# Reordering the meta-token routing, the output projection and the first token tile's routing across the tensor, scalar and vector engines

A Trainium2 kernel in raw Bass, reviewed for correctness before it was run.

## The reference

~~~python
import jax, jax.numpy as jnp
from jax import lax
import numpy as np
D_MODEL = 1024
BATCH = 1
SEQ = 512
DEPTH = 2
CHUNK = 64
N_META = 16
BLOCK_Q = 128
EPS = 1e-6
SB_HEADS = 8
SB_HEAD_DIM = D_MODEL // 16
SB_WIDTH = SB_HEADS * SB_HEAD_DIM
CONV_CH = D_MODEL // 2
CONV_K = 3
IN_COLS = 3 * SB_WIDTH + 3 * CONV_CH
POOL_WINDOWS = (2, 4, 8, 16)
POOL_CH = D_MODEL // len(POOL_WINDOWS)
PEER_HEADS = 8
PEER_NKEYS = 128
PEER_N = PEER_NKEYS * PEER_NKEYS
PEER_TOPK = 16
PEER_HALF = 128
PEER_TOKEN_BLOCK = 128
N_EVEN = (DEPTH + 1) // 2
N_ODD = DEPTH // 2
kernel_name = 'hybrid_stickbreak_conv_pool_peer_encoder'
def rms_norm(x, g):
    xf = x.astype(jnp.float32)
    y = xf * lax.rsqrt(jnp.mean(xf * xf, axis=-1, keepdims=True) + EPS)
    return (y * g.astype(jnp.float32)).astype(x.dtype)
def stick_breaking_attention(q, k, v):
    b, h, lp, dh = q.shape
    nb = lp // BLOCK_Q
    scale = dh ** -0.5
    kf = k.astype(jnp.float32)
    vf = v.astype(jnp.float32)
    qb = q.astype(jnp.float32).reshape(b, h, nb, BLOCK_Q, dh).transpose(2, 0, 1, 3, 4)
    key_pos = jnp.arange(lp)
    def one_block(args):
        q_blk, blk = args
        z = jnp.einsum('bhqd,bhkd->bhqk', q_blk, kf) * scale
        q_pos = blk * BLOCK_Q + jnp.arange(BLOCK_Q)
        causal = key_pos[None, :] < q_pos[:, None]
        log_keep = jnp.where(causal, jax.nn.log_sigmoid(-z), 0.0)
        later = lax.cumsum(log_keep, axis=3, reverse=True) - log_keep
        w = jnp.where(causal, jnp.exp(jax.nn.log_sigmoid(z) + later), 0.0)
        return jnp.einsum('bhqk,bhkd->bhqd', w, vf)
    out = lax.map(one_block, (qb, jnp.arange(nb)))
    return out.transpose(1, 2, 0, 3, 4).reshape(b, h, lp, dh).astype(v.dtype)
def causal_short_conv(u, w):
    lp = u.shape[1]
    up = jnp.pad(u, ((0, 0), (CONV_K - 1, 0), (0, 0)))
    y = w[0] * up[:, 0:lp]
    for i in range(1, CONV_K):
        y = y + w[i] * up[:, i:i + lp]
    return y
def even_layer(x, norm_g, w_in, q_g, k_g, conv_w, w_out):
    b, lp, _ = x.shape
    h = rms_norm(x, norm_g)
    proj = h @ w_in
    cuts = [SB_WIDTH, 2 * SB_WIDTH, 3 * SB_WIDTH, 3 * SB_WIDTH + CONV_CH, 3 * SB_WIDTH + 2 * CONV_CH]
    q, k, v, gate_b, gate_c, u = jnp.split(proj, cuts, axis=-1)
    q = rms_norm(q.reshape(b, lp, SB_HEADS, SB_HEAD_DIM), q_g).transpose(0, 2, 1, 3)
    k = rms_norm(k.reshape(b, lp, SB_HEADS, SB_HEAD_DIM), k_g).transpose(0, 2, 1, 3)
    v = v.reshape(b, lp, SB_HEADS, SB_HEAD_DIM).transpose(0, 2, 1, 3)
    att = stick_breaking_attention(q, k, v).transpose(0, 2, 1, 3).reshape(b, lp, SB_WIDTH)
    conv = gate_b * causal_short_conv(gate_c * u, conv_w)
    return jnp.concatenate([att, conv], axis=-1) @ w_out
def odd_layer(x, norm_g, pool_w, pool_scale):
    b, lp, _ = x.shape
    hf = rms_norm(x, norm_g).astype(jnp.float32)
    csum = jnp.pad(jnp.cumsum(hf, axis=1), ((0, 0), (1, 0), (0, 0)))
    count = jnp.arange(1, lp + 1).astype(jnp.float32)
    diffs = []
    for g, w in enumerate(POOL_WINDOWS):
        sl = slice(g * POOL_CH, (g + 1) * POOL_CH)
        c = csum[:, :, sl]
        lo = jnp.pad(c, ((0, 0), (w - 1, 0), (0, 0)))[:, :lp]
        mean = (c[:, 1:] - lo) / jnp.minimum(count, float(w))[None, :, None]
        diffs.append(mean - hf[:, :, sl])
    d = jnp.stack(diffs, axis=2)
    y = jnp.einsum('blgc,gce->blge', d, pool_w.astype(jnp.float32)).reshape(b, lp, D_MODEL)
    return (y * pool_scale.astype(jnp.float32)).astype(x.dtype)
def peer_ffn(x, norm_g, w_query, sub_keys, expert_u, expert_v):
    b, lp, d = x.shape
    h = rms_norm(x, norm_g).reshape(-1, PEER_TOKEN_BLOCK, d)
    keys = sub_keys.astype(jnp.float32)
    def one_block(hb):
        t = hb.shape[0]
        q = (hb @ w_query).astype(jnp.float32).reshape(t, PEER_HEADS, 2, PEER_HALF)
        s = jnp.einsum('thpc,phkc->thpk', q, keys)
        sv, si = lax.top_k(s, PEER_TOPK)
        cand = (sv[:, :, 0, :, None] + sv[:, :, 1, None, :]).reshape(t, PEER_HEADS, PEER_TOPK * PEER_TOPK)
        cand_idx = (si[:, :, 0, :, None] * PEER_NKEYS + si[:, :, 1, None, :]).reshape(t, PEER_HEADS, PEER_TOPK * PEER_TOPK)
        top_s, top_pos = lax.top_k(cand, PEER_TOPK)
        idx = jnp.take_along_axis(cand_idx, top_pos, axis=-1).reshape(t, PEER_HEADS * PEER_TOPK)
        gate = jax.nn.softmax(top_s, axis=-1).reshape(t, PEER_HEADS * PEER_TOPK)
        u = expert_u[idx]
        act = jax.nn.gelu(jnp.einsum('tnd,td->tn', u, hb).astype(jnp.float32))
        return jnp.einsum('tn,tnd->td', (gate * act).astype(expert_v.dtype), expert_v[idx])
    y = lax.map(one_block, h)
    return y.reshape(b, lp, d).astype(x.dtype)
def setup_inputs(seed: int = 0) -> dict:
    key = jax.random.key(seed)
    ks = jax.random.split(key, 16)
    f32 = jnp.float32
    nrm = lambda k, shape, scale: jax.random.normal(k, shape, f32) * scale
    gain = lambda k, shape: 1.0 + 0.02 * jax.random.normal(k, shape, f32)
    return {
        'x': nrm(ks[0], (BATCH, SEQ, D_MODEL), 1.0),
        'meta_tokens': nrm(ks[1], (N_META, D_MODEL), 1.0),
        'even_norm_g': gain(ks[2], (N_EVEN, D_MODEL)),
        'even_w_in': nrm(ks[3], (N_EVEN, D_MODEL, IN_COLS), D_MODEL ** -0.5),
        'even_q_norm_g': gain(ks[4], (N_EVEN, SB_HEAD_DIM)),
        'even_k_norm_g': gain(ks[5], (N_EVEN, SB_HEAD_DIM)),
        'even_conv_w': nrm(ks[6], (N_EVEN, CONV_K, CONV_CH), CONV_K ** -0.5),
        'even_w_out': nrm(ks[7], (N_EVEN, SB_WIDTH + CONV_CH, D_MODEL), (SB_WIDTH + CONV_CH) ** -0.5),
        'odd_norm_g': gain(ks[8], (N_ODD, D_MODEL)),
        'odd_pool_w': nrm(ks[9], (N_ODD, len(POOL_WINDOWS), POOL_CH, POOL_CH), POOL_CH ** -0.5),
        'odd_pool_scale': gain(ks[10], (N_ODD, D_MODEL)),
        'ffn_norm_g': gain(ks[11], (DEPTH, D_MODEL)),
        'peer_w_query': nrm(ks[12], (DEPTH, D_MODEL, PEER_HEADS * 2 * PEER_HALF), D_MODEL ** -0.5),
        'peer_sub_keys': nrm(ks[13], (DEPTH, 2, PEER_HEADS, PEER_NKEYS, PEER_HALF), PEER_HALF ** -0.5),
        'peer_u': nrm(ks[14], (DEPTH, PEER_N, D_MODEL), D_MODEL ** -0.5),
        'peer_v': nrm(ks[15], (DEPTH, PEER_N, D_MODEL), PEER_HEADS ** -0.5),
    }
def reference(x, meta_tokens, even_norm_g, even_w_in, even_q_norm_g, even_k_norm_g, even_conv_w, even_w_out, odd_norm_g, odd_pool_w, odd_pool_scale, ffn_norm_g, peer_w_query, peer_sub_keys, peer_u, peer_v):
    b, seq, d = x.shape
    total = N_META + seq
    lp = -(-total // BLOCK_Q) * BLOCK_Q
    meta = jnp.broadcast_to(meta_tokens[None].astype(x.dtype), (b, N_META, d))
    h = jnp.concatenate([meta, x], axis=1)
    h = jnp.pad(h, ((0, 0), (0, lp - total), (0, 0)))
    for layer in range(DEPTH):
        i = layer // 2
        if layer % 2 == 0:
            h = h + even_layer(h, even_norm_g[i], even_w_in[i], even_q_norm_g[i], even_k_norm_g[i], even_conv_w[i], even_w_out[i])
        else:
            h = h + odd_layer(h, odd_norm_g[i], odd_pool_w[i], odd_pool_scale[i])
        h = h + peer_ffn(h, ffn_norm_g[layer], peer_w_query[layer], peer_sub_keys[layer], peer_u[layer], peer_v[layer])
    return h[:, N_META:N_META + seq]
_drawn_inputs = setup_inputs
def setup_inputs(seed=0):
    import zlib
    import numpy as np
    out = dict(_drawn_inputs(seed))
    spreads = {}
    factors = {'even_q_norm_g': 4.287,
     'even_k_norm_g': 3.897,
     'odd_norm_g': 10.816,
     'odd_pool_scale': 10.066,
     'ffn_norm_g': 2.998}
    for name, (base, spread) in spreads.items():
        noise = np.random.default_rng([zlib.crc32(name.encode()), seed]).standard_normal(out[name].shape)
        drawn = base * np.exp(spread * noise) if base else spread * noise
        out[name] = __import__('jax').numpy.asarray(drawn.astype(out[name].dtype))
    for name, factor in factors.items():
        out[name] = (out[name] * factor).astype(out[name].dtype)
    return out
~~~

## The kernel before

This version passed the check below.

Parts that the change does not touch are left out, as marked.

~~~python
import numpy as np
import concourse.bass as bass
from concourse import mybir
from contextlib import ExitStack
F32 = mybir.dt.float32
BF16 = mybir.dt.bfloat16
U32 = mybir.dt.uint32
ALU = mybir.AluOpType
ACT = mybir.ActivationFunctionType
AX = mybir.AxisListType
P = 128
D = 1024
KD = D // P
META = 16
SEQ = 512
XT = SEQ // P
TILES = XT + 1
HEADS = 8
DH = 64
CONV = 512
GROUP = 512
EPS = 1e-6
NKEYS = 128
TOPK = 16
EXPERTS = NKEYS * NKEYS
CHUNK = 16
TILE_CHUNKS = P // CHUNK
PAIRS = TILE_CHUNKS // 2
CHUNKS = 1 + 2 * XT * TILE_CHUNKS
U_SLOTS = 4
V_SLOTS = 4
W_SLOTS = 4
LISTS = 4
WINDOWS = (2, 4, 8, 16)
PARTS = 3
BIG = 1e30
GELU_A = 2 * 0.7978845608028654
GELU_B = GELU_A * 0.044715
# ... lines 39 to 49 left out
def apart(eng):
    eng.nop(nofuse=True)
def first_piece(job):
    return 0 if isinstance(job, int) and job == 0 else PAIRS * job - (PAIRS - 1)
def rows_of(tile):
    return META if tile == XT else P
def cols_of(tile):
    return slice(SEQ, SEQ + META) if tile == XT else slice(P * tile, P * tile + P)
def program(nc, x, meta_tokens, even_norm_g, even_w_in, even_q_norm_g, even_k_norm_g, even_conv_w,
# ... lines 59 to 62 left out
    with ctx:
        def sem(name):
            return ctx.enter_context(nc.semaphore(name))
        def sb(name, shape, dt=F32, where=ctx):
            return where.enter_context(nc.sbuf_tensor(name, shape, dt))
# ... lines 68 to 74 left out
        psum = ctx.enter_context(nc.psum_tensor("psum", [P, 8, 512], F32))
# ... lines 76 to 108 left out
        WQ_EARLY = 5
# ... lines 110 to 136 left out
        ia = sb("ia", [P, 2, TOPK])
        ib = sb("ib", [P, 2, TOPK])
        iota16 = sb("iota16", [P, TOPK])
        top_s = sb("top_s", [P, P])
        top_i = sb("top_i", [P, P])
        soft = sb("soft", [P, P])
        soft_sum = sb("soft_sum", [P, HEADS])
        soft_r = sb("soft_r", [P, HEADS])
        idxT = sb("idxT", [P, CHUNKS * CHUNK], U32)
        gateT = sb("gateT", [P, CHUNKS * CHUNK])
        idx_u = [sb(f"idx_u{i}", [P, CHUNK], U32) for i in range(2)]
        idx_v = [sb(f"idx_v{i}", [P, CHUNK], U32) for i in range(2)]
        dot = [sb(f"dot{i}", [P, CHUNK]) for i in range(2)]
        weight = [sb(f"weight{i}", [P, CHUNK]) for i in range(2)]
        ga = sb("ga", [P, CHUNK])
        gb_ = sb("gb", [P, CHUNK])
        ge = sb("ge", [P, CHUNK])
        gx = sb("gx", [P, CHUNK])
        strip = sb("strip", [P, 2 * P - 1])
        zeros = sb("zeros", [P, 512], BF16)
        parts_dram = nc.dram_tensor("parts_dram", [CHUNKS, PARTS, CHUNK, D], BF16, kind="Internal").ap()
        bc = [psum[:, 0:2, :], psum[:, 2:4, :]]
        y_ps = psum[:, 4:6, :]
        FA, FB = psum[:, 6, :], psum[:, 7, :]
        s_x = [sem(f"x_loaded{t}") for t in range(TILES)]
        s_small = sem("small_loaded")
        s_win = [sem(f"w_in_loaded{i}") for i in range(2)]
        s_wout = sem("w_out_loaded")
        s_const = sem("mixer_constants_step")
        s_setup = sem("expert_constants_step")
        s_iota = sem("place_numbers_ready")
# ... lines 168 to 249 left out
        KEY_BLOCKS = [3, 2, 1, 0]
        Z_AT = {3: (0, 0), 2: (0, P), 1: (1, 0), 0: (2, 0), XT: (3, 0)}
        Z_META = (1, 384)
        SEGMENTS = [(slice(0, 1), 0, 384), (slice(1, 2), 0, 400), (slice(2, 4), 0, 512)]
# ... lines 254 to 256 left out
        NEWTON = 4
        SPLIT = 4
        TOPK_STEPS = 34
        GATE_STEPS = 2
        POOL_STEPS = NEWTON + 1
# ... lines 262 to 273 left out
        META_ROWS = hres[0:META, XT, :]
        def mixer_sync(sp_):
            for t in range(XT):
                sp_.dma_start(hres[:, t, :], x[0, P * t:P * t + P, :]).then_inc(s_x[t], 16)
            sp_.dma_start(hres[0:META, XT, :], meta_tokens[:, :]).then_inc(s_x[XT], 16)
            w_in = even_w_in[0].rearrange("(k p) n -> p k n", p=P)
            for g in range(6):
# ... lines 281 to 295 left out
            sp_.wait_ge(s_fm_ps, 12)
            sp_.dma_start(w_out_sb, even_w_out[0].rearrange("(k p) n -> p k n", p=P)).then_inc(s_wout, 16)
        SMALL = 6 * 16
        def wq_sync(sp_, layer, k0, k1):
# ... lines 300 to 307 left out
            elif k0 == 0:
                sp_.wait_ge(s_q_ps, first_piece(5))
            w = peer_w_query[layer].rearrange("(k p) n -> p k n", p=P)
            for k in range(k0, k1):
# ... lines 312 to 335 left out
        ODD_LOADS = 6 * 16
# ... lines 337 to 376 left out
        MIXER_CONSTANTS = 20
# ... lines 378 to 410 left out
        SETUP_STEPS = 4 + 8 + 1 + 8 + PARTS + 4 + 4
        def mixer_tensor(pe):
# ... lines 413 to 462 left out
            def scores(h, par):
# ... lines 464 to 469 left out
                nc.tensor.matmul(psum[:, 4 * par + Z_META[0], Z_META[1]:Z_META[1] + META], kT[par][:, SEQ:SEQ + P],
                                 qT[par][:, SEQ:SEQ + META], start=False, stop=True,
                                 skip_group_check=True).then_inc(s_z, 1)
            def add(bank, cols, lhsT, rhs):
                return nc.tensor.matmul(psum[:, bank, cols], lhsT, rhs, start=False, stop=True, skip_group_check=True)
            def subtract_later(h, par, segment):
# ... lines 476 to 492 left out
            def attend(h, par):
# ... lines 494 to 500 left out
                nc.tensor.matmul(psum[0:DH, 4 * par + 1, 0:META], vs[par][0:META, XT, :],
                                 wts[0:META, Z_META[0], Z_META[1]:Z_META[1] + META], start=True, stop=True).then_inc(s_av, 1)
            def head(h, par, more=True):
                if more:
                    transpose_qk(h + 1, 1 - par)
                subtract_later(h, par, 0)
                subtract_later(h, par, 1)
                if more:
                    scores(h + 1, 1 - par)
                subtract_later(h, par, 2)
                attend(h, par)
            transpose_qk(0, 0)
            scores(0, 0)
            with pe.Fori(0, HEADS // 2 - 1) as pair:
                head(2 * pair, 0)
                head(2 * pair + 1, 1)
            head(HEADS - 2, 0)
            head(HEADS - 1, 1, more=False)
            pe.wait_ge(s_att, 2 * HEADS)
            pe.wait_ge(s_conv, 8)
            pe.wait_ge(s_wout, 16)
            project_tensor(pe, 0)
        PROJECTED = [XT] + list(range(XT))
        def project_tensor(pe, place):
            t = PROJECTED[place]
            for half in range(2):
                i = 2 * place + half
                if i >= 4:
                    pe.wait_ge(s_mix, i - 3)
                for k in range(KD):
                    last = nc.tensor.matmul(psum[0:rows_of(t), i % 4, :], catT[:, k, cols_of(t)],
                                            w_out_sb[:, k, 512 * half:512 * half + 512], start=(k == 0), stop=(k == KD - 1))
                last.then_inc(s_proj, 1)
        def add_projected(dve, place, dst, n):
            for half in range(2):
                dve.wait_ge(s_proj, 2 * place + half + 1)
                bank = psum[0:n, bass.ds((2 * place + half) % 4, 1), :].rearrange("p a b -> p (a b)")
                v = dst[:, 512 * half:512 * half + 512]
                nc.vector.tensor_tensor(v, v, bank, ALU.add).then_inc(s_mix, 1)
        def mixer_scalar(act):
            nc.scalar.preload_act_table_set("natural_log_exp_and_others")
            act.wait_ge(s_const, MIXER_CONSTANTS)
            a = Steps(act, s_act)
            for t in range(TILES):
                n = rows_of(t)
                act.wait_ge(s_x[t], 16)
                a.did(nc.scalar.activation(sp[t % 2][0:n, 0:2, :].rearrange("p a b -> p (a b)"),
                                           hres[0:n, t, :], ACT.Square, accum_out=ss[0:n, t:t + 1]))
                a.settle()
            a.did(nc.scalar.activation(rstd[:, :], ss[:, :], ACT.Ln, scale=1.0 / D, bias=eps_col[:, :]))
            a.settle()
            nc.scalar.activation(rstd[:, :], rstd[:, :], ACT.Exp, scale=-0.5).then_inc(s_ss, 1)
            for g in range(3):
                for t in range(TILES):
                    i = TILES * g + t
                    n = rows_of(t)
                    act.wait_ge(s_qkv_ps, i + 1)
                    nc.scalar.copy(qkv[0:n, t, g, :], psum[0:n, 4 + i % 4, :]).then_inc(s_qkv, 1)
            for i in range(8):
                act.wait_ge(s_fm_ps, i + 1)
                dst = gate_b[:, i, :] if i < 4 else conv_in[:, i - 4, 2:2 + META + SEQ]
                nc.scalar.copy(dst[:, META:META + SEQ], psum[:, 4 + 2 * (i % 2), :]).then_inc(s_fm_a, 1)
                nc.scalar.copy(dst[:, 0:META], psum[:, 5 + 2 * (i % 2), 0:META]).then_inc(s_fm_a, 1)
            act.wait_ge(s_ssqk, TILES)
            a.did(nc.scalar.activation(rqk[:, :, :], ssqk[:, :, :], ACT.Ln, scale=1.0 / DH, bias=eps_col[:, :]))
            a.settle()
            nc.scalar.activation(rqk[:, :, :], rqk[:, :, :], ACT.Exp, scale=-0.5).then_inc(s_rqk0, 1)
            def take_v(h, par):
                if not (isinstance(h, int) and h < 2):
                    act.wait_ge(s_av, h - 1)
                nc.scalar.copy(vs[par][:, :, :], qkv[:, :, 2, bass.ts(h, DH)]).then_inc(s_v_in, 1)
            def copy_qk(h, par):
                act.wait_ge(s_qkT_ps, h + 1)
                for i, (dst, gain) in enumerate(((qT[par], qg8), (kT[par], kg))):
                    bank = 4 * par + 2 * i
                    nc.scalar.activation(dst[:, 0:SEQ], psum[0:DH, bank, :], ACT.Copy, scale=gain[:, 0:1]).then_inc(s_qkT, 1)
                    nc.scalar.activation(dst[:, SEQ:SEQ + META], psum[0:DH, bank + 1, 0:META], ACT.Copy,
                                         scale=gain[:, 0:1]).then_inc(s_qkT, 1)
            LOG_STEPS = ((ACT.Abs, 0, 0), (ACT.Abs, 1, 0), (ACT.Exp, 0, 1), (ACT.Abs, 2, 0), (ACT.Exp, 1, 2), (ACT.Ln, 0, 3),
# ... lines 580 to 598 left out
            def copy_out(h, par, block):
                act.wait_ge(s_av, h + 1)
                rows = slice(DH * par, DH * par + DH)
                nc.scalar.copy(catT[rows, block, 0:SEQ], psum[0:DH, 4 * par, :]).then_inc(s_att, 1)
                nc.scalar.copy(catT[rows, block, SEQ:SEQ + META], psum[0:DH, 4 * par + 1, 0:META]).then_inc(s_att, 1)
            def head(h, par, block, more=True, take=True):
                if more:
                    copy_qk(h + 1, 1 - par)
# ... lines 607 to 627 left out
        def mixer_vector(dve):
# ... lines 629 to 634 left out
            for t in range(TILES):
                n = rows_of(t)
                dve.wait_ge(s_x[t], 16)
                if t >= 2:
                    dve.wait_ge(s_xnT, t - 1)
                nc.vector.tensor_scalar(xn[0:n, t % 2, :], hres[0:n, t, :], rstd[0:n, t:t + 1], None, ALU.mult).then_inc(s_xn, 1)
                dve.wait_ge(s_xnT, t + 1)
                for half in range(2):
# ... lines 643 to 648 left out
            for t in range(TILES):
# ... lines 650 to 656 left out
                nc.vector.tensor_reduce(ssqk[0:n, t, :], xn[0:n, t % 2, :].rearrange("p (h c) -> p h c", c=DH), AX.X,
                                        ALU.add).then_inc(s_ssqk, 1)
            dve.wait_ge(s_rqk0, 1)
            flat = rqk[:, :, :].rearrange("p a b -> p (a b)")
            newton(dve, d, flat, ssqk[:, :, :].rearrange("p a b -> p (a b)"), DH, flat, s_rqk)
            for m in range(4):
# ... lines 663 to 673 left out
                for i in (1, 2):
                    d.did(nc.vector.scalar_tensor_tensor(out=conv_y[:, :], in0=cin[:, i:i + n], scalar=conv_w[:, i, m:m + 1],
                                                         in1=conv_y[:, :], op0=ALU.mult, op1=ALU.add))
                    d.settle()
                nc.vector.tensor_tensor(catT[:, 4 + m, 0:SEQ], conv_y[:, META:n], gate_b[:, m, META:n], ALU.mult).then_inc(s_conv, 1)
                nc.vector.tensor_tensor(catT[:, 4 + m, SEQ:SEQ + META], conv_y[:, 0:META], gate_b[:, m, 0:META],
                                        ALU.mult).then_inc(s_conv, 1)
            dve.wait_ge(s_rqk, 1)
            before = d.n
            HEAD_STEPS = 7
            def scale_qk(h, par):
                if not (isinstance(h, int) and h < 2):
                    dve.wait_ge(s_qkT_ps, h - 1)
                for i, dst in enumerate((qs[par], ks[par])):
                    scale = rqk[:, :, bass.ds(h + HEADS * i, 1)].to_broadcast([P, TILES, DH])
                    nc.vector.tensor_tensor(dst[:, :, :], qkv[:, :, i, bass.ts(h, DH)], scale, ALU.mult).then_inc(s_qk_in, 1)
            def softplus(h, par):
                s = Steps(dve, s_dve, before + HEAD_STEPS * h)
                for segment, logs in enumerate((6, 8, 9)):
# ... lines 693 to 707 left out
                    if segment:
                        dve.wait_ge(s_sp, 3 * h + segment)
                    else:
                        s.settle()
                    v = z_cols(sp[par], b)[:, P:]
                    nc.vector.tensor_tensor(v, v, z_cols(sp[par], b + 1), ALU.add).then_inc(s_sp, 1)
                assert s.n == HEAD_STEPS
            scale_qk(0, 0)
            scale_qk(1, 1)
            with dve.Fori(0, HEADS // 2 - 1) as pair:
                for hh in range(2):
                    softplus(2 * pair + hh, hh)
                    scale_qk(2 * pair + hh + 2, hh)
            softplus(HEADS - 2, 0)
            softplus(HEADS - 1, 1)
            add_projected(dve, 0, META_ROWS, META)
        def keys_tensor(pe, layer, half):
            pe.wait_ge(s_keys_raw[half], 32 * (layer + 1))
            wait(pe, s_keys, 2 * (2 * layer + half))
            if layer and not half:
                pe.wait_ge(s_routed, first_piece(5) + 1)
                pe.wait_ge(s_idx, 5)
            for i in range(8):
                last = nc.tensor.transpose((FA, FB)[i // 4][:, P * (i % 4):P * (i % 4) + P],
                                           raw_keys(layer, half)[:, i, :], ident[:, :])
            last.then_inc(s_keys_ps, 1)
        def keys_scalar(act, layer, half):
            lists = keysT[:, :, :].rearrange("c (h a) k -> c a h k", a=2)
            act.wait_ge(s_keys_ps, 2 * layer + half + 1)
            for p_ in range(2):
                nc.scalar.copy(lists[:, p_, 4 * half:4 * half + 4, :],
# ... lines 739 to 748 left out
        def transposed_scalar(act, job, n):
            act.wait_ge(s_hbT_ps, job + 1)
            for half in range(2):
                nc.scalar.copy(hbT[:, 4 * half:4 * half + 4, 0:n],
                               (FA, FB)[half][:, 0:4 * n].rearrange("p (k n) -> p k n", k=4)).then_inc(s_hbT, 1)
        def norm_vector(dve, job, n, src, layer):
            dve.wait_ge(s_hguess, job + 1)
            newton(dve, Steps(dve, s_hnewton, (NEWTON + 1) * job), rstd[0:n, 0:1], ss[0:n, 0:1], D, rstd[0:n, 0:1], s_hnewton)
# ... lines 757 to 760 left out
                                           op0=ALU.mult, op1=ALU.mult).then_inc(s_hb, 1)
            dve.wait_ge(s_hb, job + 1)
        def split_vector(dve, job, n, step):
            if step == 1:
                dve.wait_ge(s_hbT_ps, job + 1)
            if step:
                dve.wait_ge(s_split, SPLIT * job + step)
            if step % 2 == 0:
                nc.vector.tensor_copy(part[step // 2][0:n, :], hb[0:n, :]).then_inc(s_split if step < SPLIT else s_parts, 1)
            else:
                nc.vector.tensor_tensor(hb[0:n, :], hb[0:n, :], part[step // 2][0:n, :], ALU.subtract).then_inc(s_split, 1)
        def start_tensor(pe, job, n, layer):
            pe.wait_ge(s_hb, job + 1)
            pe.wait_ge(s_keys, 4 * (layer + 1))
            pe.wait_ge(s_wq, 16 * KD * (layer + 1))
            pe.wait_ge(s_routed, first_piece(job) + 1)
            if not (isinstance(job, int) and job <= 1):
                pe.wait_ge(s_idx, job)
            wait(pe, s_hbT, 2 * job)
            wait(pe, s_qT, first_piece(job))
            for k in range(KD):
                last = nc.tensor.transpose((FA, FB)[k // 4][:, n * (k % 4):n * (k % 4) + n], hb[0:n, P * k:P * k + P],
                                           ident[0:n, 0:n])
            last.then_inc(s_hbT_ps, 1)
        def query_tensor(pe, piece, s, n, k0, k1, dst):
            for k in range(k0, k1):
                ins = nc.tensor.matmul(dst[0:n, :], hbT[:, k, 0:n], wq[:, k, bass.ts(s, 512)],
                                       start=(k == 0), stop=(k == KD - 1))
            if k1 == KD:
                ins.then_inc(s_q_ps, 1)
        def query_scalar(act, piece, n, src):
            act.wait_ge(s_q_ps, piece + 1)
            nc.scalar.copy(q_sb[0:n, :], src[0:n, :]).then_inc(s_q, 1)
        def queryT_tensor(pe, piece, n):
            pe.wait_ge(s_q, piece)
            apart(pe)
            for i in range(LISTS):
                last = nc.tensor.transpose(FB[:, n * i:n * i + n], q_sb[0:n, P * i:P * i + P], ident[0:n, 0:n])
            last.then_inc(s_qT_ps, 1)
        def queryT_scalar(act, piece, n):
            act.wait_ge(s_qT_ps, piece)
            nc.scalar.copy(q_T[:, :, 0:n], FB[:, 0:LISTS * n].rearrange("p (a n) -> p a n", a=LISTS)).then_inc(s_qT, 1)
        GROUPS = HEADS // 2
        META_BANKS = [psum[:, 4 + g, :] for g in range(GROUPS)]
        META_Q = [gateT[0:META, 0:512], gateT[0:META, 512:1024], q_sb[0:META, :], work[0:META, :]]
# ... lines 806 to 819 left out
        def meta_scores_tensor(pe):
# ... lines 821 to 825 left out
            last.then_inc(s_sc, 1)
        def meta_scalar(act):
            for g in range(GROUPS):
                act.wait_ge(s_meta_q_ps, g + 1)
                nc.scalar.copy(META_Q[g], META_BANKS[g][0:META, :]).then_inc(s_meta_q, 1)
            act.wait_ge(s_q_ps, 1)
            nc.scalar.copy(metaT, QUERY_BANK[:, 0:LISTS * GROUPS * META]).then_inc(s_qT, 1)
            act.wait_ge(s_cleared, 1)
            act.wait_ge(s_sc, 1)
            for g in range(GROUPS):
                nc.scalar.copy(cand[32 * g:32 * g + META, :], META_BANKS[g][0:META, :]).then_inc(s_spread, 1)
        def meta_tail_tensor(pe):
            pe.wait_ge(s_gate, 1)
            w = 2 * TOPK
            nc.tensor.transpose(META_BANKS[1][0:w, 0:P], soft[:, 0:w], ident[:, :])
            nc.tensor.transpose(META_BANKS[1][0:w, P:2 * P], top_i[:, 0:w], ident[:, :]).then_inc(s_gateT, 1)
        def meta_tables_scalar(act):
            act.wait_ge(s_gateT, 1)
            both = META_BANKS[1][0:2 * TOPK, 0:2 * P].rearrange("p (a n) -> p a n", a=2)
            for g in range(GROUPS):
                nc.scalar.copy(cand[32 * g:32 * g + 32, 0:2 * META].rearrange("p (a n) -> p a n", a=2),
                               both[:, :, 32 * g:32 * g + META]).then_inc(s_spread, 1)
        def meta_tables_vector(dve):
            dve.wait_ge(s_spread, 2 * GROUPS)
            nc.vector.tensor_copy(gateT[:, 0:META], cand[:, 0:META])
            nc.vector.tensor_scalar(idxT[:, 0:META], cand[:, META:2 * META], 0.0, None, ALU.add).then_inc(s_idx, 1)
        def scores_tensor(pe, piece, s, n):
            pe.wait_ge(s_qT, piece + 1)
            for i in range(LISTS):
                lists = keysT[:, bass.ds(LISTS * s + i, 1), :].rearrange("p a k -> p (a k)")
                last = nc.tensor.matmul(FA[0:n, P * i:P * i + P], q_T[:, i, 0:n], lists, start=True, stop=True)
            last.then_inc(s_sc, 1)
        s_read = sem("key_scores_read")
        s_meta_q_ps = sem("meta_queries_multiplied")
        s_meta_q = sem("meta_queries_copied")
        s_cleared = sem("meta_rows_cleared")
        s_spread = sem("meta_rows_spread")
        s_routed_in = sem("key_numbers_as_floats")
        s_onehot = sem("onehot_step")
        def topk_stages(dve, piece, s, n, meta=False):
            c = Steps(dve, s_topk, TOPK_STEPS * piece)
            e = Steps(dve, s_onehot, 8 * piece)
# ... lines 868 to 874 left out
            def best8(vals, src):
                c.settle()
                apart(dve)
                for i in range(len(src)):
                    c.did(nc.vector.max(vals[r, i, 0:8], src[i]))
            def numbers8(vals, idx, src, dst, done=None):
                c.settle()
                apart(dve)
                for i in range(len(src)):
                    c.did(nc.vector.max_index(idx[r, i, 0:8], vals[r, i, 0:8], src[i]))
                for i in range(len(src)):
# ... lines 886 to 888 left out
                    else:
                        c.did(ins)
            def next8(vals, dst):
                c.settle()
                apart(dve)
                for i in range(len(dst)):
                    c.did(nc.vector.max(vals[r, i, 8:16], dst[i]))
            def next_numbers8(vals, idx, dst):
                c.settle()
                apart(dve)
                for i in range(len(dst)):
                    c.did(nc.vector.max_index(idx[r, i, 8:16], vals[r, i, 8:16], dst[i]))
            def lists_best():
                if meta:
                    dve.wait_ge(s_spread, GROUPS)
                else:
                    dve.wait_ge(s_sc, piece + 1)
                apart(dve)
                for i in range(LISTS):
                    c.did(nc.vector.max(sv[r, i, 0:8], lists[i]))
            def lists_numbers():
                numbers8(sv, si, lists, works, s_read)
                dve.wait_ge(s_read, piece + 1)
            def sums():
                c.settle()
# ... lines 914 to 928 left out
            def look_up():
                e.settle()
                dve.wait_ge(s_routed_in, piece + 1)
                for a_, hot in ((0, cand4), (1, work4)):
                    for h in range(2):
# ... lines 934 to 939 left out
            def number():
                c.settle()
                nc.vector.scalar_tensor_tensor(out=top_i[r, bass.ts(s, 2 * TOPK)], in0=ia[r, :, :].rearrange("p a b -> p (a b)"),
                                               scalar=float(NKEYS), in1=ib[r, :, :].rearrange("p a b -> p (a b)"),
                                               op0=ALU.mult, op1=ALU.add).then_inc(s_routed, 1)
                dve.wait_ge(s_routed, piece + 2)
                assert c.n == TOPK_STEPS and e.n == 8, c.n
            return [lists_best, lists_numbers, lambda: next8(sv, works), lambda: next_numbers8(sv, si, works), sums,
                    lambda: best8(tv, cands), lambda: numbers8(tv, tpos, cands, cworks), lambda: next8(tv, cworks),
                    lambda: next_numbers8(tv, tpos, cworks), split_places, look_up, add_up, number]
        TOPK_STAGES = 13
        def logits_vector(dve, job, n, heads=HEADS):
            r = slice(0, n)
            dve.wait_ge(s_routed, first_piece(job + 1) + 1)
            t3 = top_s[r, 0:TOPK * heads].rearrange("p (h k) -> p h k", k=TOPK)
            s3 = soft[r, 0:TOPK * heads].rearrange("p (h k) -> p h k", k=TOPK)
# ... lines 956 to 966 left out
        def tables_vector(dve, job, n, col, layer):
            dve.wait_ge(s_gateT, job + 1)
            nc.vector.tensor_copy(gateT[:, bass.ds(col, n)], FB[:, 0:n])
            nc.vector.tensor_scalar(idxT[:, bass.ds(col, n)], FB[:, P:P + n], float(EXPERTS * layer), None,
                                    ALU.add).then_inc(s_idx, 1)
        def tail_scalar(act, job, n, heads=HEADS):
            act.wait_ge(s_exp_in, job + 1)
            nc.scalar.activation(soft[0:n, 0:TOPK * heads], soft[0:n, 0:TOPK * heads], ACT.Exp).then_inc(s_exp, 1)
        def tail_tensor(pe, job, n):
            pe.wait_ge(s_gate, job + 1)
            apart(pe)
            nc.tensor.transpose(FB[:, 0:n], soft[0:n, :], ident[0:n, 0:n])
            nc.tensor.transpose(FB[:, P:P + n], top_i[0:n, :], ident[0:n, 0:n]).then_inc(s_gateT, 1)
        def pool_norm_scalar(act, k, jobs, n, src):
            act.wait_ge(s_yadd, k + 1)
# ... lines 982 to 1123 left out
        def gelu_weights(dve, u, par):
# ... lines 1125 to 1133 left out
            nc.vector.tensor_tensor(weight[par][:, :], gx[:, :], ge[:, :], ALU.mult).then_inc(s_weight, 1)
        def dots_vector(dve, u, par, hooks=(), first=False):
            for i in range(CHUNK):
                dve.wait_ge(s_u[i % U_SLOTS], 16 * ((CHUNK // U_SLOTS) * u + i // U_SLOTS + 1))
# ... lines 1138 to 1144 left out
            gelu_argument(dve, u, par)
        def take_sum(dve, tiles, dst, n):
            dve.wait_ge(s_y, tiles + 1)
            nc.vector.tensor_tensor(dst, dst, y_ps[0:n, :, :].rearrange("p a b -> p (a b)"), ALU.add).then_inc(s_yadd, 1)
            dve.wait_ge(s_yadd, tiles + 1)
        def tile_of(slot, n=P):
            return hres[0:n, bass.ds(slot, 1), :].rearrange("p a d -> p (a d)")
        LAST = 2 * XT - 1
        QUERY_BANK = psum[:, 4, :]
# ... lines 1154 to 1202 left out
        def _(sp_):
# ... lines 1204 to 1247 left out
            sp_.wait_ge(s_yadd, 2 + LAST)
            sp_.dma_start(out[0].rearrange("(t p) d -> p t d", p=P), hres[:, 0:XT, :]).then_inc(s_out, 16)
            sp_.wait_ge(s_out, 16)
        @block.gpsimd
        def _(pool):
            n = mixer_constants(pool)
            assert n == MIXER_CONSTANTS
            expert_constants(pool)
            pool.wait_ge(s_proj, 2 * TILES)
            gather_pool(pool, 0, None, 0)
            gather_pool(pool, 1, None, 1)
# ... lines 1259 to 1263 left out
            with pool.Fori(0, LAST) as j:
                with pool.Fori(0, PAIRS) as s:
                    pair(j, s)
            with pool.Fori(0, PAIRS - 1) as s:
                pair(LAST, s)
            gather_pool(pool, None, CHUNKS - 2, 1)
            gather_pool(pool, None, CHUNKS - 1, 0)
        @block.scalar
        def _(act):
            mixer_scalar(act)
            act.wait_ge(s_mix, 2)
            norm_scalar(act, 0, META, META_ROWS)
            keys_scalar(act, 0, 0)
            keys_scalar(act, 0, 1)
            transposed_scalar(act, 0, META)
            meta_scalar(act)
            act.wait_ge(s_mix, 4)
            norm_scalar(act, 1, P, tile_of(0))
            tail_scalar(act, 0, P, 2)
            transposed_scalar(act, 1, P)
            query_scalar(act, 1, P, QUERY_BANK)
            meta_tables_scalar(act)
            queryT_scalar(act, 1, P)
            with act.Fori(1, PAIRS) as s:
                query_scalar(act, first_piece(1) + s, P, QUERY_BANK)
                queryT_scalar(act, first_piece(1) + s, P)
            tail_scalar(act, 1, P)
            def pair(j, s, first=(), second=(), stage_last=True):
                u = TILE_CHUNKS * j + 3 + 2 * s
                stage_u(act, u + 1, 0)
                stage_v(act, u - 1, 0)
                gelu_scalar(act, u - 1)
                columns_scalar(act, u - 2, 1, 2 * CHUNK * s, first)
                if stage_last:
                    stage_u(act, u + 2, 1)
                stage_v(act, u, 1)
                gelu_scalar(act, u)
                columns_scalar(act, u - 1, 0, 2 * CHUNK * s + CHUNK, second)
            def iteration(j, start=(), keys=()):
                with act.Fori(0, 2) as s:
                    pair(j, s, *routing_scalar(act, j + 2, s))
                pair(j, 2, [(1, lambda: tail_scalar(act, j + 2, P))], keys)
                act.wait_ge(s_idx, j + 3)
                pair(j, 3, start)
            act.wait_ge(s_idx, 2)
            stage_u(act, 0, 0)
            stage_u(act, 1, 1)
            act.wait_ge(s_mix, 2 * TILES)
            norm_scalar(act, 2, P, tile_of(1))
            stage_u(act, 2, 0)
# ... lines 1314 to 1329 left out
            with act.Fori(0, PAIRS - 2) as s:
                pair(LAST, s)
            pair(LAST, PAIRS - 2, stage_last=False)
            stage_v(act, CHUNKS - 1, 0)
            gelu_scalar(act, CHUNKS - 1)
            columns_scalar(act, CHUNKS - 2, 1, 2 * CHUNK * (PAIRS - 1))
            columns_scalar(act, CHUNKS - 1, 0, 2 * CHUNK * (PAIRS - 1) + CHUNK)
        @block.vector
        def _(dve):
            mixer_vector(dve)
            dve.wait_ge(s_iota, 1)
            nc.vector.memset(tv[:, :, :], 0.0).then_inc(s_routed, 1)
            dve.wait_ge(s_routed, 1)
            nc.vector.memset(cand[:, :], 0.0).then_inc(s_cleared, 1)
            norm_vector(dve, 0, META, META_ROWS, 0)
            add_projected(dve, 1, tile_of(0), P)
            for i in range(SPLIT + 1):
                split_vector(dve, 0, META, i)
            for stage in topk_stages(dve, 0, 0, P, meta=True):
                stage()
            norm_vector(dve, 1, P, tile_of(0), 0)
            logits_vector(dve, 0, P, 2)
            for i in range(SPLIT + 1):
                split_vector(dve, 1, P, i)
            gates_vector(dve, 0, P, 2)
            add_projected(dve, 2, tile_of(1), P)
            meta_tables_vector(dve)
            with dve.Fori(0, 2) as s:
                for stage in topk_stages(dve, first_piece(1) + s, s, P):
                    stage()
                add_projected(dve, s + 3, tile_of(s + 2), P)
            with dve.Fori(2, PAIRS) as s:
                for stage in topk_stages(dve, first_piece(1) + s, s, P):
                    stage()
            logits_vector(dve, 1, P)
            gates_vector(dve, 1, P)
            tables_vector(dve, 1, P, META, 0)
            def pair(j, s, first=(), second=()):
                u = TILE_CHUNKS * j + 3 + 2 * s
                dots_vector(dve, u, 1, first)
                dots_vector(dve, u + 1, 0, second)
            def iteration(j, layer, start=()):
                job = j + 2
                with dve.Fori(0, 2) as s:
                    pair(j, s, *routing_vector(dve, job, s))
                pair(j, 2, [(0, lambda: logits_vector(dve, job, P)), (2, lambda: gates_vector(dve, job, P)),
                            (4, lambda: tables_vector(dve, job, P, META + P * (j + 1), layer))])
                pair(j, 3, start)
                take_sum(dve, j + 1, tile_of(j % XT), P)
            dots_vector(dve, 0, 0, first=True)
            norm_vector(dve, 2, P, tile_of(1), 0)
            dots_vector(dve, 1, 1, [(2 + i, lambda i=i: split_vector(dve, 2, P, i)) for i in range(SPLIT + 1)])
            dots_vector(dve, 2, 0)
            take_sum(dve, 0, META_ROWS, META)
            pool_norm_vector(dve, 0, META, META_ROWS)
            with dve.Fori(0, 2) as j:
                iteration(j, 0, start_stages_vector(dve, j + 3, None, tile_of(j + 2)))
            iteration(2, 0, start_stages_vector(dve, 5, 1, tile_of(0)))
            with dve.Fori(3, 6) as j:
                iteration(j, 1, start_stages_vector(dve, j + 3, j - 1, tile_of(j - 2)))
            iteration(LAST - 1, 1)
            with dve.Fori(0, PAIRS - 1) as s:
                pair(LAST, s)
            gelu_weights(dve, CHUNKS - 1, 0)
            take_sum(dve, LAST + 1, tile_of(XT - 1), P)
        @block.tensor
        def _(pe):
            mixer_tensor(pe)
            keys_tensor(pe, 0, 0)
            keys_tensor(pe, 0, 1)
            project_tensor(pe, 1)
            start_tensor(pe, 0, META, 0)
            meta_queries_tensor(pe)
            meta_scores_tensor(pe)
            project_tensor(pe, 2)
            pe.wait_ge(s_spread, GROUPS)
            start_tensor(pe, 1, P, 0)
            pe.wait_ge(s_hbT, 4)
            query_tensor(pe, first_piece(1), 0, P, 0, KD, QUERY_BANK)
            meta_tail_tensor(pe)
            def piece(s, more=True):
                queryT_tensor(pe, first_piece(1) + s, P)
                pe.wait_ge(s_read, first_piece(1) + s)
                scores_tensor(pe, first_piece(1) + s, s, P)
                if more:
                    query_tensor(pe, first_piece(1) + s + 1, s + 1, P, 0, KD, QUERY_BANK)
            piece(0)
            project_tensor(pe, 3)
            piece(1)
            project_tensor(pe, 4)
            piece(2)
            piece(3, more=False)
            tail_tensor(pe, 1, P)
            def pair(j, s, first=(), second=()):
                u = TILE_CHUNKS * j + 3 + 2 * s
                fetched = PAIRS * j + 1 + s
                experts_tensor(pe, u, u - 2, 1, fetched + 1, first)
                experts_tensor(pe, u + 1, u - 1, 0, fetched + 2, second)
            def iteration(j, start=(), keys=()):
                open_sum(pe, j + 1)
                with pe.Fori(0, 2) as s:
                    pair(j, s, *routing_tensor(pe, j + 2, s))
                pair(j, 2, [(3, lambda: tail_tensor(pe, j + 2, P))], keys)
                pair(j, 3, start)
                close_sum(pe)
            pe.wait_ge(s_setup, SETUP_STEPS)
            pe.wait_ge(s_mix, 2 * TILES)
            experts_tensor(pe, 0, None, 0, 1)
            start_tensor(pe, 2, P, 0)
# ... lines 1439 to 1455 left out
_INS = ["x", "meta_tokens", "even_norm_g", "even_w_in", "even_q_norm_g", "even_k_norm_g", "even_conv_w", "even_w_out",
        "odd_norm_g", "odd_pool_w", "odd_pool_scale", "ffn_norm_g", "peer_w_query", "peer_sub_keys", "peer_u", "peer_v"]
def kernel(**inputs):
# ... lines 1459 to 1462 left out
    for name in _INS:
        a = np.ascontiguousarray(inputs[name])
        arrays[f"in_{name}"] = a
        args.append(nc.dram_tensor(f"in_{name}", a.shape, mybir.dt.from_np(a.dtype), kind="ExternalInput").ap())
    out = nc.dram_tensor("out", (1, SEQ, D), F32, kind="ExternalOutput").ap()
# ... lines 1468 to 1471 left out
~~~

## The change

The change fills idle time between the mixer and the expert layers. The output projection is cut into half-tile units, so single halves fit between the first tile's routing pieces. The first tile's norm and queries start before the meta tokens' top-k has finished. The meta tables move from `cand` to their own `meta_tables` buffer, so their transposes and copies can run beside the first tile's top-k.

~~~diff
--- before.py
+++ after.py
@@ -148,9 +148,9 @@
         idx_v = [sb(f"idx_v{i}", [P, CHUNK], U32) for i in range(2)]
         dot = [sb(f"dot{i}", [P, CHUNK]) for i in range(2)]
         weight = [sb(f"weight{i}", [P, CHUNK]) for i in range(2)]
         ga = sb("ga", [P, CHUNK])
-        gb_ = sb("gb", [P, CHUNK])
+        meta_tables = sb("meta_tables", [P, 2 * META])
         ge = sb("ge", [P, CHUNK])
         gx = sb("gx", [P, CHUNK])
         strip = sb("strip", [P, 2 * P - 1])
         zeros = sb("zeros", [P, 512], BF16)
@@ -519,25 +519,23 @@
             pe.wait_ge(s_att, 2 * HEADS)
             pe.wait_ge(s_conv, 8)
             pe.wait_ge(s_wout, 16)
             project_tensor(pe, 0)
+            project_tensor(pe, 1)
         PROJECTED = [XT] + list(range(XT))
-        def project_tensor(pe, place):
-            t = PROJECTED[place]
-            for half in range(2):
-                i = 2 * place + half
-                if i >= 4:
-                    pe.wait_ge(s_mix, i - 3)
-                for k in range(KD):
-                    last = nc.tensor.matmul(psum[0:rows_of(t), i % 4, :], catT[:, k, cols_of(t)],
-                                            w_out_sb[:, k, 512 * half:512 * half + 512], start=(k == 0), stop=(k == KD - 1))
-                last.then_inc(s_proj, 1)
-        def add_projected(dve, place, dst, n):
-            for half in range(2):
-                dve.wait_ge(s_proj, 2 * place + half + 1)
-                bank = psum[0:n, bass.ds((2 * place + half) % 4, 1), :].rearrange("p a b -> p (a b)")
-                v = dst[:, 512 * half:512 * half + 512]
-                nc.vector.tensor_tensor(v, v, bank, ALU.add).then_inc(s_mix, 1)
+        def project_tensor(pe, i):
+            t, half = PROJECTED[i // 2], i % 2
+            if i >= 4:
+                pe.wait_ge(s_mix, i - 3)
+            for k in range(KD):
+                last = nc.tensor.matmul(psum[0:rows_of(t), i % 4, :], catT[:, k, cols_of(t)],
+                                        w_out_sb[:, k, 512 * half:512 * half + 512], start=(k == 0), stop=(k == KD - 1))
+            last.then_inc(s_proj, 1)
+        def add_projected(dve, i):
+            dve.wait_ge(s_proj, i + 1)
+            t, c = PROJECTED[i // 2], slice(512 * (i % 2), 512 * (i % 2) + 512)
+            v = hres[0:rows_of(t), t, c]
+            nc.vector.tensor_tensor(v, v, psum[0:rows_of(t), i % 4, :], ALU.add).then_inc(s_mix, 1)
         def mixer_scalar(act):
             nc.scalar.preload_act_table_set("natural_log_exp_and_others")
             act.wait_ge(s_const, MIXER_CONSTANTS)
             a = Steps(act, s_act)
@@ -719,9 +717,10 @@
                     softplus(2 * pair + hh, hh)
                     scale_qk(2 * pair + hh + 2, hh)
             softplus(HEADS - 2, 0)
             softplus(HEADS - 1, 1)
-            add_projected(dve, 0, META_ROWS, META)
+            add_projected(dve, 0)
+            add_projected(dve, 1)
         def keys_tensor(pe, layer, half):
             pe.wait_ge(s_keys_raw[half], 32 * (layer + 1))
             wait(pe, s_keys, 2 * (2 * layer + half))
             if layer and not half:
@@ -772,10 +771,12 @@
         def start_tensor(pe, job, n, layer):
             pe.wait_ge(s_hb, job + 1)
             pe.wait_ge(s_keys, 4 * (layer + 1))
             pe.wait_ge(s_wq, 16 * KD * (layer + 1))
-            pe.wait_ge(s_routed, first_piece(job) + 1)
-            if not (isinstance(job, int) and job <= 1):
+            if isinstance(job, int) and job == 1:
+                pe.wait_ge(s_spread, GROUPS)
+            elif not isinstance(job, int) or job > 1:
+                pe.wait_ge(s_routed, first_piece(job) + 1)
                 pe.wait_ge(s_idx, job)
             wait(pe, s_hbT, 2 * job)
             wait(pe, s_qT, first_piece(job))
             for k in range(KD):
@@ -842,14 +843,14 @@
         def meta_tables_scalar(act):
             act.wait_ge(s_gateT, 1)
             both = META_BANKS[1][0:2 * TOPK, 0:2 * P].rearrange("p (a n) -> p a n", a=2)
             for g in range(GROUPS):
-                nc.scalar.copy(cand[32 * g:32 * g + 32, 0:2 * META].rearrange("p (a n) -> p a n", a=2),
+                nc.scalar.copy(meta_tables[32 * g:32 * g + 32, :].rearrange("p (a n) -> p a n", a=2),
                                both[:, :, 32 * g:32 * g + META]).then_inc(s_spread, 1)
         def meta_tables_vector(dve):
             dve.wait_ge(s_spread, 2 * GROUPS)
-            nc.vector.tensor_copy(gateT[:, 0:META], cand[:, 0:META])
-            nc.vector.tensor_scalar(idxT[:, 0:META], cand[:, META:2 * META], 0.0, None, ALU.add).then_inc(s_idx, 1)
+            nc.vector.tensor_copy(gateT[:, 0:META], meta_tables[:, 0:META])
+            nc.vector.tensor_scalar(idxT[:, 0:META], meta_tables[:, META:2 * META], 0.0, None, ALU.add).then_inc(s_idx, 1)
         def scores_tensor(pe, piece, s, n):
             pe.wait_ge(s_qT, piece + 1)
             for i in range(LISTS):
                 lists = keysT[:, bass.ds(LISTS * s + i, 1), :].rearrange("p a k -> p (a k)")
@@ -1275,17 +1276,19 @@
             norm_scalar(act, 0, META, META_ROWS)
             keys_scalar(act, 0, 0)
             keys_scalar(act, 0, 1)
             transposed_scalar(act, 0, META)
-            meta_scalar(act)
             act.wait_ge(s_mix, 4)
             norm_scalar(act, 1, P, tile_of(0))
-            tail_scalar(act, 0, P, 2)
+            meta_scalar(act)
             transposed_scalar(act, 1, P)
             query_scalar(act, 1, P, QUERY_BANK)
+            queryT_scalar(act, 1, P)
+            tail_scalar(act, 0, P, 2)
+            query_scalar(act, 2, P, QUERY_BANK)
             meta_tables_scalar(act)
-            queryT_scalar(act, 1, P)
-            with act.Fori(1, PAIRS) as s:
+            queryT_scalar(act, 2, P)
+            with act.Fori(2, PAIRS) as s:
                 query_scalar(act, first_piece(1) + s, P, QUERY_BANK)
                 queryT_scalar(act, first_piece(1) + s, P)
             tail_scalar(act, 1, P)
             def pair(j, s, first=(), second=(), stage_last=True):
@@ -1341,30 +1344,35 @@
             nc.vector.memset(tv[:, :, :], 0.0).then_inc(s_routed, 1)
             dve.wait_ge(s_routed, 1)
             nc.vector.memset(cand[:, :], 0.0).then_inc(s_cleared, 1)
             norm_vector(dve, 0, META, META_ROWS, 0)
-            add_projected(dve, 1, tile_of(0), P)
+            add_projected(dve, 2)
+            add_projected(dve, 3)
             for i in range(SPLIT + 1):
                 split_vector(dve, 0, META, i)
+            norm_vector(dve, 1, P, tile_of(0), 0)
             for stage in topk_stages(dve, 0, 0, P, meta=True):
                 stage()
-            norm_vector(dve, 1, P, tile_of(0), 0)
             logits_vector(dve, 0, P, 2)
             for i in range(SPLIT + 1):
                 split_vector(dve, 1, P, i)
             gates_vector(dve, 0, P, 2)
-            add_projected(dve, 2, tile_of(1), P)
-            meta_tables_vector(dve)
-            with dve.Fori(0, 2) as s:
-                for stage in topk_stages(dve, first_piece(1) + s, s, P):
+            for s in range(PAIRS):
+                stages = topk_stages(dve, first_piece(1) + s, s, P)
+                for stage in stages[:-1]:
                     stage()
-                add_projected(dve, s + 3, tile_of(s + 2), P)
-            with dve.Fori(2, PAIRS) as s:
-                for stage in topk_stages(dve, first_piece(1) + s, s, P):
-                    stage()
+                if s == 0:
+                    dve.wait_ge(s_gateT, 1)
+                stages[-1]()
+                if s + 1 < PAIRS:
+                    add_projected(dve, 4 + s)
+                if s == 0:
+                    meta_tables_vector(dve)
             logits_vector(dve, 1, P)
             gates_vector(dve, 1, P)
             tables_vector(dve, 1, P, META, 0)
+            for i in range(3 + PAIRS, 2 * TILES):
+                add_projected(dve, i)
             def pair(j, s, first=(), second=()):
                 u = TILE_CHUNKS * j + 3 + 2 * s
                 dots_vector(dve, u, 1, first)
                 dots_vector(dve, u + 1, 0, second)
@@ -1396,30 +1404,29 @@
         def _(pe):
             mixer_tensor(pe)
             keys_tensor(pe, 0, 0)
             keys_tensor(pe, 0, 1)
-            project_tensor(pe, 1)
+            project_tensor(pe, 2)
+            project_tensor(pe, 3)
             start_tensor(pe, 0, META, 0)
             meta_queries_tensor(pe)
             meta_scores_tensor(pe)
-            project_tensor(pe, 2)
-            pe.wait_ge(s_spread, GROUPS)
             start_tensor(pe, 1, P, 0)
             pe.wait_ge(s_hbT, 4)
             query_tensor(pe, first_piece(1), 0, P, 0, KD, QUERY_BANK)
-            meta_tail_tensor(pe)
             def piece(s, more=True):
                 queryT_tensor(pe, first_piece(1) + s, P)
                 pe.wait_ge(s_read, first_piece(1) + s)
                 scores_tensor(pe, first_piece(1) + s, s, P)
                 if more:
                     query_tensor(pe, first_piece(1) + s + 1, s + 1, P, 0, KD, QUERY_BANK)
-            piece(0)
-            project_tensor(pe, 3)
-            piece(1)
-            project_tensor(pe, 4)
-            piece(2)
-            piece(3, more=False)
+            for s in range(PAIRS):
+                piece(s, more=s + 1 < PAIRS)
+                project_tensor(pe, 4 + s)
+                if s == 0:
+                    meta_tail_tensor(pe)
+            for i in range(4 + PAIRS, 2 * TILES):
+                project_tensor(pe, i)
             tail_tensor(pe, 1, P)
             def pair(j, s, first=(), second=()):
                 u = TILE_CHUNKS * j + 3 + 2 * s
                 fetched = PAIRS * j + 1 + s
~~~

## The check

The check is the build for the chip, then a run in the instruction-level simulator with its race detector on. The run must end, and the outputs must be finite and agree with the reference within bounds. The ways it can end:

A. it passes
B. a data race: two accesses to the same memory (SBUF, PSUM or DRAM) that nothing orders, a PSUM bank conflict among them
C. a semaphore race: a wait that different increments can meet, or an increment or clear that is not ordered with a wait and can change what the wait sees
D. deadlock or hang: instructions wait on each other for ever, whether the build finds the cycle, the simulator stops, or the run times out
E. NaN or inf turns up in an output or on the way
F. wrong values: finite, but they differ from the reference by more than the check allows
G. a read of memory that was never written or still holds another tile's data, or an access out of bounds
H. the build refuses the kernel: no space, an operand or instruction that the hardware rules do not allow, or a check of the builder such as low-precision accumulation
I. the chip stops the program with an error

## The review, before the run

**Projection halves.** PE issues halves 0–1 in the mixer, 2–3 after the keys, 4–7 after the four pieces and 8–9 before `tail_tensor`. The vector engine adds 0–1, 2–3, then 4, 5 and 6 after pieces s=0, 1, 2, and 7–9 after `tables_vector`.
- Half i reuses bank `i % 4` under `pe.wait_ge(s_mix, i - 3)`, which means add i−4 is done.
- Halves 8 and 9 need `s_mix` 5 and 6. These come from adds 4 and 5, before the vector engine waits for `s_gateT` 2, so there is no cycle through `tail_tensor`.
- `s_proj` and `s_mix` both end at 10, which equals `2 * TILES`. Experts reuse banks 0–3 only after that, and gathers wait for `s_proj` 10.

**Looser `start_tensor`.** Job 0 loses only `s_routed >= 1`, and `s_hb` comes after that memset on the vector engine. Job 1 now waits for `s_spread >= GROUPS`. By then banks 4–7 have been copied to `cand`, so FA, FB and QUERY_BANK are free. Jobs above 1 keep their waits; job 2 needs `s_routed` 6, which is the memset plus pieces 0–4.

**Early norm of tile 0.** `norm_scalar(1)` now precedes `meta_scalar`. It follows `transposed_scalar(0)`, which waits for `s_hbT_ps`, which follows `s_hb` 1. Job 0's use of `rstd` and `ss` is therefore over. `norm_vector(1)` overwrites `hb` after all of `split_vector(0)`, whose step 1 waits for the PE transposes.

**Scalar order.** `tail_scalar(0)` now sits behind `queryT_scalar(1)`.
- That copy needs `s_qT_ps` 1 from `piece(0)`, which needs only `s_q` 1, so `s_exp` 1 still arrives for `gates_vector(0)`.
- `piece(0)` then needs `s_read` 1 from the meta top-k, which is already past.
- `meta_tail_tensor` waits for `s_gate` 1, and `meta_tables_scalar` waits for `s_gateT` 1.
- `piece(1)` needs `s_q` 2, which `query_scalar(2)` gives before `meta_tables_scalar`. No loop closes.

**`top_i` and `soft` reuse.** Piece 1 writes `top_i[:, 0:32]` in its last stage while `meta_tail_tensor` may still read it. `dve.wait_ge(s_gateT, 1)` before `stages[-1]()` closes that. `soft` is next written by `logits_vector(1)`, later still.

**Meta tables.** Four copies of 32 rows by 32 columns fill all of `meta_tables`, and the vector engine waits for `s_spread` 8. `cand` is free for piece 1. Bank 5 is next written well after those copies, through `s_q` 3. `gateT[0:META]` as query storage is finished long before.

**Query buffers.** `q_sb` is overwritten by `query_scalar(2)` after `s_qT_ps` 1. `q_T` is overwritten after the PE transposes that follow the earlier scores. QUERY_BANK is rewritten only after `s_q`. FA is rewritten only after `s_read`.

**Unrolled loops.** `topk_stages` takes a Python integer piece, as the meta call already did. Piece numbers 1–4 match the scalar side: 1, 2, then `Fori(2, PAIRS)`.

**Numerics.** No arithmetic changes, only order and storage.

**Least trust.** The unseen scratch of the Square in `norm_scalar`. It formerly ran after `meta_scalar` had seen the meta queries finish. It now runs while PE reads `hbT` for them. FA/FB as scratch is unlikely, since job 0's norm already ran beside the key transposes. If the scratch is `hb` guarded by `s_parts`, all is well. If it is `hbT`, this is a race.

Second is the removal of `gb_`: a leftover use in unseen gelu code would stop the build. The new buffer also takes 64 more bytes per partition.

A 71%, B 13%, C 2%, D 4%, E 1%, F 3%, G 1%, H 4%, I 1%.

Forecast: A

## The result

The version passed the check.

## An earlier try

An earlier version of this change failed with a data race:

~~~text
RaceCondition: Single-core race (core 0)
WRITE(cand) without proper synchronization with prior op READ(cand) which is DVE instruction #275, but this WRITE is only synchronized with DVE instructions through #247.
Prior Instruction I-6425 : DVE MatchReplace out=[dt.float32@work_set:[[512, 128], [1, 256]]] in=[dt.float32@tv_set:[[32, 128], [1, 8]], dt.float32@cand_set:[[512, 128], [1, 256]]] imm_value=-3e+38  update:S[topk_step]++1
Current Instruction I-2186 : ACT TensorCopy wait:S[gates_transposed]>=1 out=[dt.float32@cand_set:[[512, 32], [1, 32]]] in=[dt.float32@psum_set+2560:[[4096, 32], [128, 2], [1, 16]]]  update:S[meta_rows_spread]++1
~~~

From that version to this one:

~~~diff
--- before.py
+++ after.py
@@ -143,19 +143,19 @@
         soft_sum = sb("soft_sum", [P, HEADS])
         soft_r = sb("soft_r", [P, HEADS])
         idxT = sb("idxT", [P, CHUNKS * CHUNK], U32)
         gateT = sb("gateT", [P, CHUNKS * CHUNK])
         idx_u = [sb(f"idx_u{i}", [P, CHUNK], U32) for i in range(2)]
         idx_v = [sb(f"idx_v{i}", [P, CHUNK], U32) for i in range(2)]
         dot = [sb(f"dot{i}", [P, CHUNK]) for i in range(2)]
         weight = [sb(f"weight{i}", [P, CHUNK]) for i in range(2)]
         ga = sb("ga", [P, CHUNK])
-        gb_ = sb("gb", [P, CHUNK])
+        meta_tables = sb("meta_tables", [P, 2 * META])
         ge = sb("ge", [P, CHUNK])
         gx = sb("gx", [P, CHUNK])
         strip = sb("strip", [P, 2 * P - 1])
         zeros = sb("zeros", [P, 512], BF16)
         parts_dram = nc.dram_tensor("parts_dram", [CHUNKS, PARTS, CHUNK, D], BF16, kind="Internal").ap()
         bc = [psum[:, 0:2, :], psum[:, 2:4, :]]
         y_ps = psum[:, 4:6, :]
         FA, FB = psum[:, 6, :], psum[:, 7, :]
         s_x = [sem(f"x_loaded{t}") for t in range(TILES)]
@@ -838,24 +838,24 @@
         def meta_tail_tensor(pe):
             pe.wait_ge(s_gate, 1)
             w = 2 * TOPK
             nc.tensor.transpose(META_BANKS[1][0:w, 0:P], soft[:, 0:w], ident[:, :])
             nc.tensor.transpose(META_BANKS[1][0:w, P:2 * P], top_i[:, 0:w], ident[:, :]).then_inc(s_gateT, 1)
         def meta_tables_scalar(act):
             act.wait_ge(s_gateT, 1)
             both = META_BANKS[1][0:2 * TOPK, 0:2 * P].rearrange("p (a n) -> p a n", a=2)
             for g in range(GROUPS):
-                nc.scalar.copy(cand[32 * g:32 * g + 32, 0:2 * META].rearrange("p (a n) -> p a n", a=2),
+                nc.scalar.copy(meta_tables[32 * g:32 * g + 32, :].rearrange("p (a n) -> p a n", a=2),
                                both[:, :, 32 * g:32 * g + META]).then_inc(s_spread, 1)
         def meta_tables_vector(dve):
             dve.wait_ge(s_spread, 2 * GROUPS)
-            nc.vector.tensor_copy(gateT[:, 0:META], cand[:, 0:META])
-            nc.vector.tensor_scalar(idxT[:, 0:META], cand[:, META:2 * META], 0.0, None, ALU.add).then_inc(s_idx, 1)
+            nc.vector.tensor_copy(gateT[:, 0:META], meta_tables[:, 0:META])
+            nc.vector.tensor_scalar(idxT[:, 0:META], meta_tables[:, META:2 * META], 0.0, None, ALU.add).then_inc(s_idx, 1)
         def scores_tensor(pe, piece, s, n):
             pe.wait_ge(s_qT, piece + 1)
             for i in range(LISTS):
                 lists = keysT[:, bass.ds(LISTS * s + i, 1), :].rearrange("p a k -> p (a k)")
                 last = nc.tensor.matmul(FA[0:n, P * i:P * i + P], q_T[:, i, 0:n], lists, start=True, stop=True)
             last.then_inc(s_sc, 1)
         s_read = sem("key_scores_read")
         s_meta_q_ps = sem("meta_queries_multiplied")
         s_meta_q = sem("meta_queries_copied")
@@ -1351,20 +1351,24 @@
                 split_vector(dve, 0, META, i)
             norm_vector(dve, 1, P, tile_of(0), 0)
             for stage in topk_stages(dve, 0, 0, P, meta=True):
                 stage()
             logits_vector(dve, 0, P, 2)
             for i in range(SPLIT + 1):
                 split_vector(dve, 1, P, i)
             gates_vector(dve, 0, P, 2)
             for s in range(PAIRS):
-                for stage in topk_stages(dve, first_piece(1) + s, s, P):
+                stages = topk_stages(dve, first_piece(1) + s, s, P)
+                for stage in stages[:-1]:
                     stage()
+                if s == 0:
+                    dve.wait_ge(s_gateT, 1)
+                stages[-1]()
                 if s + 1 < PAIRS:
                     add_projected(dve, 4 + s)
                 if s == 0:
                     meta_tables_vector(dve)
             logits_vector(dve, 1, P)
             gates_vector(dve, 1, P)
             tables_vector(dve, 1, P, META, 0)
             for i in range(3 + PAIRS, 2 * TILES):
                 add_projected(dve, i)
~~~

## Which parts matter

Each of these was run through the same check:

- the change without its part at lines 846 to 1287 (from `nc.scalar.copy(cand[32 * g:32 * g + 32, 0:2 * META].rearrange("p (a n)`) of the kernel before: deadlocked ("DeadlockException: Deadlock detected! / simulate(): machine quiescent with 45 timeline(s) still parked — deadlock: /   core 0 I-102: parked on SemWait { wait: SyncWait { sync_type: semaphore, id: 139, ant_name: Some("out_projected"), wait_mode: sem_ge_imm, wait_value: Some(10), wait_reg: None }, receive_overhead_ns: 0 }")

## Why

**`cand` and the meta tables.** In the kernel before, `meta_tables_vector(dve)` ran ahead of the first tile's top-k, so the ScalarE copies into `cand` were consumed before that top-k used `cand`. The change moves `meta_tail_tensor(pe)` behind `piece(0)`, and `meta_tables_vector(dve)` behind the whole s = 0 trip. The only wait in `meta_tables_scalar` is `act.wait_ge(s_gateT, 1)`, which implies that VectorE has finished the meta gates and nothing later.

The earlier try kept `cand` as the destination and raced. Its ACT TensorCopy with `wait:S[gates_transposed]>=1` wrote `cand` while synchronized with DVE instructions only "through #247", and DVE instruction #275, past that point, is a MatchReplace reading `cand`. That read belongs to the first tile's s = 0 trip. The meta top-k ends before the gates, and VectorE cannot leave that trip until `dve.wait_ge(s_spread, 2 * GROUPS)`.

In this version the copies fill `meta_tables`. In the printed code only those copies write it and only `meta_tables_vector` reads it, after `s_spread` has reached 8.

**`top_i` and `soft`.** The meta transposes read `soft[:, 0:w]` and `top_i[:, 0:w]` with w = 32. The last stage of piece 1 writes `top_i[r, bass.ts(s, 2 * TOPK)]` with s = 0, the same 32 columns. Piece 1 starts on `s_sc` 2, which TensorE gives before `meta_tail_tensor`, so that wait does not order the pair.

`dve.wait_ge(s_gateT, 1)` ahead of `stages[-1]()` does. It also covers `soft`, next written by `logits_vector(dve, 1, P)`. The earlier try lacked this wait, but its report names only `cand`. The fixed `cand` without the wait was not run.

**ScalarE order.** On TensorE, `piece(0)` comes before `meta_tail_tensor(pe)`. Inside `piece(0)`, `scores_tensor` waits for `s_qT` 2, which `queryT_scalar(act, 1, P)` gives. The new ScalarE order puts that copy ahead of `meta_tables_scalar(act)`.

The run without the part at lines 846 to 1287 shows why. In the old order `meta_tables_scalar(act)` stands before `queryT_scalar(act, 1, P)`. ScalarE then waits for `s_gateT` 1, held by `meta_tail_tensor`, which is later on TensorE. TensorE waits in `piece(0)` for `s_qT` 2, held by the later `queryT_scalar`. That run deadlocked.

The printed waiter wants `out_projected` at 10, as in `pool.wait_ge(s_proj, 2 * TILES)`. `project_tensor(pe, 4 + s)` stands behind `piece(0)`, so the count stays at 4. The report does not print the cycle itself; it is worked from the code.

**Projection halves.** Half i reuses bank `i % 4` after `pe.wait_ge(s_mix, i - 3)`. Halves 8 and 9 stand before `tail_tensor(pe, 1, P)` and need `s_mix` 5 and 6. Adds 4 and 5 give these after trips s = 0 and s = 1, before `tables_vector` waits for `s_gateT` 2. Moving adds 4 to 6 behind `tables_vector` would close a cycle (not run).

**First tile's early start.** `start_tensor` for job 1 waits for `s_spread` 4, so the four bank copies are finished before FA, FB and bank 4 are rewritten. `norm_vector(dve, 1, ...)` overwrites `hb` after `split_vector(dve, 0, ...)`, whose step 1 waits for TensorE's transposes.

**Not settled.** The run without a part also undid the move to `meta_tables`, so it does not test the ScalarE order alone. The weaker job-1 wait, the earlier norm and the half-tile split were not run separately. Nothing shown says whether the change saves time.

## On a chip

Per the Trainium skill's page "PSUM — Partial Sum Buffer", two engines in one bank and quadrant at once raise an error on the chip and can give wrong data. The new order runs the meta transposes and their ScalarE copies in bank 5 beside work in banks 4, 6 and 7; the semaphores keep each bank apart by the code, but nothing shown is a chip run.

## The review in hindsight

The forecast was right. The deciding steps were the `top_i` check ("`dve.wait_ge(s_gateT, 1)` before `stages[-1]()` closes that") and the walk through the ScalarE order ending in "No loop closes". The pass bears out the second, and the deadlock of the run that kept the old order shows that this order matters. The review went through `queryT_scalar(1)`, `piece(0)`, `meta_tail_tensor` and `meta_tables_scalar`, but did not name the wait of `piece(0)` for `s_qT` 2, on which that deadlock turns.

One real thinness: on why the tables had to leave `cand`, the review says no more than "`cand` is free for piece 1". The review did not say that `s_gateT` 1 leaves ScalarE unordered with piece 1's top-k, which is what the earlier try raced on.

The place it trusted least, the scratch of the Square in `norm_scalar`, gave no trouble in the simulator. It lies in lines left out, so the doubt was fair and kept in proportion at 13% for a race.

## What to carry to other kernels

When a consumer moves later so that other work can overlap, list every buffer that the producer and consumer borrowed from that work. Here the tables left `cand` for a buffer of their own, and `top_i` got a wait before its next write. When one engine's order changes, walk the same steps on each engine it trades semaphores with: new TensorE order with the old ScalarE order deadlocked. A parked wait in a deadlock report may be only a victim of the cycle, so trace back from the count it lacks.
